# A change to a kernel

A Trainium2 kernel in Tile for eight cores. Each change is traced through the code before it is run; then its result is given, and at the end why.

## The inputs

From the reference program:

~~~python
D_MODEL = 2048
BATCH = 1
SEQ = 256
DEPTH = 1
CHUNK = 64
PLE_DIM = 256
ATT_HEAD_DIM = 64
ATT_HEADS = D_MODEL // ATT_HEAD_DIM
ATT_KV_HEADS = ATT_HEADS // 8
WINDOW = 128
WIN_CHUNKS = WINDOW // CHUNK
ROPE_THETA = 10000.0
ATT_WIDTH = ATT_HEADS * ATT_HEAD_DIM
ATT_KV_WIDTH = ATT_KV_HEADS * ATT_HEAD_DIM
DN_KEY_DIM = 128
DN_VAL_DIM = 128
DN_HEADS = D_MODEL // DN_VAL_DIM
DN_QK_WIDTH = DN_HEADS * DN_KEY_DIM
DN_V_WIDTH = DN_HEADS * DN_VAL_DIM
DN_CONV_CH = 2 * DN_QK_WIDTH + DN_V_WIDTH
CONV_WIDTH = 4
D_FF = ((8 * D_MODEL + 3 * 256 - 1) // (3 * 256)) * 256
IN_SPLITS = (ATT_WIDTH, ATT_KV_WIDTH, ATT_KV_WIDTH, DN_QK_WIDTH, DN_QK_WIDTH, DN_V_WIDTH,
             DN_V_WIDTH, DN_HEADS, DN_HEADS, D_MODEL, D_MODEL)
IN_IS_VALUE = (False, False, True, False, False, True, False, False, False, False, False)
IN_WIDTH = sum(IN_SPLITS)
LN_EPS = 1e-5
RMS_EPS = 1e-6
L2_EPS = 1e-6
DEEPNORM_ALPHA = (2.0 * DEPTH) ** 0.25
~~~

The reference program's inputs, by name, type and shape, before any split over the cores:

~~~text
x: bfloat16 [1, 256, 2048]
p: bfloat16 [1, 1, 256, 256]
w_in: bfloat16 [1, 2048, 14880]
b_in: bfloat16 [1, 14880]
att_sinks: bfloat16 [1, 32]
dn_conv_w: bfloat16 [1, 4, 6144]
dn_a_log: bfloat16 [1, 16]
dn_dt_bias: bfloat16 [1, 16]
dn_norm_g: bfloat16 [1, 128]
w_br_att: bfloat16 [1, 2048, 2048]
w_br_dn: bfloat16 [1, 2048, 2048]
w_out: bfloat16 [1, 2048, 2048]
ln_mix_g: bfloat16 [1, 2048]
ln_mix_b: bfloat16 [1, 2048]
w_ffn_gate: bfloat16 [1, 2048, 5632]
w_ffn_up: bfloat16 [1, 2048, 5632]
w_ffn_down: bfloat16 [1, 5632, 2048]
w_ple_gate: bfloat16 [1, 2048, 2048]
b_ple_gate: bfloat16 [1, 2048]
w_ple_proj: bfloat16 [1, 256, 2048]
ln_ffn_g: bfloat16 [1, 2048]
ln_ffn_b: bfloat16 [1, 2048]
~~~

## The kernel

This version passes the check below. Parts that the changes do not touch are left out, as marked.

~~~python
from contextlib import ExitStack
import ml_dtypes
import numpy as np
import concourse.bass as bass
from concourse import mybir
F32 = mybir.dt.float32
BF = mybir.dt.bfloat16
ALU = mybir.AluOpType
AF = mybir.ActivationFunctionType
AX = mybir.AxisListType
ALPHA = 2.0**0.25
C8 = ("core_a", "core_b", "hbm")
AQ, AK, AV, DQ, DK, DV, DZ, DB, DA, GA, GB = (
# ... lines 14 to 31 left out
CB = {}
def _consts():
    bf = ml_dtypes.bfloat16
    parts = []
    def put(name, a):
        a = np.asarray(a, np.float32)
        full = np.zeros((128, a.shape[1]), np.float32)
        if a.shape[0] == 64:
            a = np.concatenate([a, a], axis=0)
        full[: a.shape[0]] = a
        CB[name] = (sum(p.shape[1] for p in parts), a.shape[0], a.shape[1])
        parts.append(full)
    perm = np.zeros((128, 128))
    for m in range(128):
        if m % 64 < 32:
            perm[m + 32, m] = -1.0
# ... lines 48 to 53 stand in the diff
        m = ((i[:, None] // b) % 2 == 0) & (i[None, :] // b == i[:, None] // b + 1)
        put("mask%d" % b, m)
    d = np.arange(128) % 32
    ang = np.arange(256, dtype=np.float32)[None, :] * (
        np.float32(10000.0) ** (-d.astype(np.float32) / 32.0))[:, None]
    put("cos", np.cos(ang))
    put("sin", np.sin(ang))
    ahi = np.float32(bf(2 * ALPHA))
    alo = np.float32(2 * ALPHA) - ahi
    put("ahi", np.eye(128) * ahi)
    put("alo", np.eye(128) * alo)
    cb = np.concatenate(parts, axis=1).astype(bf)
    u = (i[:, None] <= i[None, :]).astype(np.float32)
    ls = (i[:, None] > i[None, :]).astype(np.float32)
    cf = np.concatenate([u, ls, np.ones((64, 128), np.float32)], axis=1)
    e32 = np.zeros((128, 32), np.float32)
    e32[:32] = np.eye(32)
    cf = np.concatenate([np.concatenate([cf, cf], axis=0), e32], axis=1)
    i2 = np.concatenate([np.eye(64), np.eye(64)], axis=0)
    ci = np.concatenate([np.eye(128), np.ones((128, 128)), i2], axis=1).astype(bf)
    return cb, cf, ci
def kernel(tc, ins, outs):
    with ExitStack() as es:
        _kernel(tc, ins, outs, es)
def _kernel(tc, ins, outs, es_):
    nc = tc.nc
    pid = nc.partition_id()
# ... lines 81 to 84 left out
    x = ins["x"][0]
    w_in = ins["w_in"][0]
    b_in = ins["b_in"]
    out = outs[0][0]
    V, A, P, PE = nc.vector, nc.scalar, nc.gpsimd, nc.tensor
    def bc(ap, shape):
        return ap.to_broadcast(shape)
    enter = es_.enter_context
    wp = enter(tc.sbuf_pool(name="w", bufs=1))
    gp = enter(tc.sbuf_pool(name="g", bufs=1))
    sp = enter(tc.sbuf_pool(name="s", bufs=1))
    pp = enter(tc.psum_pool(name="ps", bufs=1))
    def PS(shape, dt=F32, tag="a"):
        return pp.tile(shape, dt, name="ps" + tag, tag=tag, bufs={"c": 4, "f": 2, "a": 2}[tag])
    def S(shape, dt, name):
        return sp.tile(shape, dt, name=name)
    bA = gp.tile([128, 4096], BF, name="bA")
    G = gp.tile([128, 12288], BF, name="G")
    st_g = gp.tile([8, 2, 512], BF, name="st_g")
    fs_g = gp.tile([128, 2, 8, 2], F32, name="fs_g")
# ... lines 105 to 111 stand in the diff
    dnb = G[:, 0:4096].rearrange("p (a r f) -> p a r f", a=2, r=8)
    merb = G[:, 4096:8192].rearrange("p (a r f) -> p a r f", a=2, r=8)
    act0 = G[:, 0:6144].rearrange("p (r f) -> p r f", r=8)
    act1 = G[:, 6144:12288].rearrange("p (i r f) -> p i r f", i=3, r=8)
    def scratch(i, dt, parts, a):
        v = G[0:parts, 8192 + i * 512:8192 + (i + 1) * 512]
        if dt == F32:
            v = v.bitcast(F32)
        return v.rearrange("p (a b) -> p a b", a=a)
    def scratch2(i):
        return G[:, 4096 + i * 256:4096 + (i + 1) * 256].rearrange("p (a b) -> p a b", a=4)
    si = iter(cc.sems)
    def gather(dst, src, pat="R p f -> S p R f"):
        sem = next(si)
        inc = cc.remote_dma_broadcast_einops(dst, src, remote_sem=sem, repeat=pat)
        cc.wait_inc(sem, inc, acquire=[dst])
    ep_ctx = tc.sbuf_pool(name="early", bufs=1)
    ea_ = ep_ctx.__enter__()
    def E(shape, dt, name, tag=None, bufs=None):
        kw = {} if tag is None else dict(tag=tag, bufs=bufs or 1)
        return ea_.tile(shape, dt, name=name, **kw)
    ci = S([128, 320], BF, "ci")
    A.dma_start(out=ci[:], in_=ci_d[:, :])
    cb = S([128, cb_np.shape[1]], BF, "cb")
    cf = S([128, 288], F32, "cf")
    nc.scalar.preload_act_table_set("natural_log_exp_and_others")
    wft = wp.tile([128, 16, 2, 256], BF, name="wft")
    xr = x.rearrange("(t p) c -> p t c", p=128)
    xsl = []
    for q in range(4):
        xs = wft[:, 2 * q:2 * q + 2].rearrange("p a z b -> p (a z b)").rearrange("p (t c) -> p t c", t=2)
        nc.sync.dma_start(out=xs, in_=xr[:, :, q * 512:(q + 1) * 512])
        xsl.append(xs)
    def C(name):
        o, p, n = CB[name]
        return cb[:p, o:o + n]
    o256 = pid * 256
# ... lines 149 to 155 stand in the diff
    bbias = S([32, 1], BF, "bbias")
    A.dma_start(out=bbias[:], in_=b_in[0, DB:DB + 32].rearrange("(p o) -> p o", o=1), allow_slow_non_contiguous=True)
    alog = S([128, 2], BF, "alog")
    A.dma_start(out=alog[:], in_=ins["dn_a_log"][:, :].to_broadcast([128, 2]))
    dtb = S([128, 2], BF, "dtb")
    A.dma_start(out=dtb[:], in_=ins["dn_dt_bias"][:, :].to_broadcast([128, 2]))
    A.dma_start(out=cf[:], in_=cf_d[:, :])
    half = S([128, 4], F32, "half")
    P.memset(half[:], 0.5)
    nhalf = S([128, 2], F32, "nhalf")
    P.memset(nhalf[:], -0.5)
    xc = E([128, 6, 260], BF, "xc")
    P.memset(xc[:, :, 0:3], 0.0)
    qbd = E([128, 2, 4, 2, 64], BF, "qbd")
    P.memset(qbd[:], 0.0)
    eps2 = S([128, 2], F32, "eps2")
    P.memset(eps2[:, 0:1], 4e-6 * 4e-6 * 128)
    ident, ones, idd = ci[:, 0:128], ci[:, 128:256], ci[:, 256:320]
    U, Ls, ones_f = cf[:, 0:64], cf[:, 64:128], cf[:, 128:256]
    xT = E([128, 16, 256], BF, "xT")
    for q in range(4):
        tp = PS([128, 4, 256], BF, "c")
        for k in range(4):
            for t in range(2):
                PE.transpose(tp[:, k, t * 128:(t + 1) * 128], xsl[q][:, t, k * 128:(k + 1) * 128], ident)
        V.tensor_copy(xT[:, q * 4:q * 4 + 2, :], tp[:, 0:2])
        A.copy(xT[:, q * 4 + 2:q * 4 + 4, :], tp[:, 2:4])
    def wtile(cols, name):
        return wp.tile([128, 16, cols], BF, name=name, tag="w8", bufs=9)
    def wload(t, src, c0, n, pieces=1):
        r = src.rearrange("(k p) c -> p k c", p=128)
        st = 16 // pieces
        for i in range(pieces):
            nc.sync.dma_start(out=t[:, i * st:(i + 1) * st, c0:c0 + n], in_=r[:, i * st:(i + 1) * st, :])
    def wcols(base, n, mul=None):
        off = base + (o256 if mul is None else mul)
# ... lines 192 to 199 stand in the diff
    wdq = wtile(256, "wdq")
# ... lines 201 to 215 stand in the diff
    nc.sync.dma_start(out=rows2[24:40, :], in_=ins["ln_mix_b"][0].rearrange("(k c) -> k c", c=128))
    nc.sync.dma_start(out=rows2[40:42, :], in_=ins["ln_mix_g"][0, bass.ds(o256, 256)].rearrange("(j c) -> j c", j=2))
    nc.sync.dma_start(out=rows2[42:44, :], in_=ins["ln_mix_b"][0, bass.ds(o256, 256)].rearrange("(j c) -> j c", j=2))
    sink = S([128, 2], BF, "sink")
    for hh in range(2):
        nc.sync.dma_start(
            out=sink[hh * 64:(hh + 1) * 64, :],
            in_=ins["att_sinks"][0, :].rearrange("(j h) -> h j", h=2)[hh:hh + 1, :].to_broadcast([64, 2]),
            allow_slow_non_contiguous=True)
    wga = wtile(256, "wga")
# ... lines 226 to 233 stand in the diff
    wload(wbrd, ins["w_br_dn"][0], 0, 256)
    wpp = wp.tile([128, 2, 256], BF, name="wpp")
    nc.sync.dma_start(out=wpp[:], in_=ins["w_ple_proj"][0].rearrange("(k p) c -> p k c", p=128))
    pls = E([128, 2, 256], BF, "pls")
    nc.sync.dma_start(out=pls[:], in_=ins["p"][0, 0].rearrange("(t p) c -> p t c", p=128))
    bpg = S([1, 256], BF, "bpg")
    nc.sync.dma_start(out=bpg[:], in_=ins["b_ple_gate"][:, :])
    lng = S([128, 256], BF, "lng")
    lnb = S([128, 256], BF, "lnb")
    nc.sync.dma_start(out=lng[:], in_=ins["ln_ffn_g"][:, :].to_broadcast([128, 256]))
    nc.sync.dma_start(out=lnb[:], in_=ins["ln_ffn_b"][:, :].to_broadcast([128, 256]))
    wout = wtile(256, "wout")
    wload(wout, ins["w_out"][0], 0, 256)
    wfg, wfu = ins["w_ffn_gate"][0], ins["w_ffn_up"][0]
    wg01 = wtile(256, "wg01")
    wload(wg01, wfg[:, 0:256], 0, 256)
    wu01 = wtile(256, "wu01")
# ... lines 251 to 257 stand in the diff
    wload(wu23, wfu[:, 256:512], 0, 256)
    wpg = wtile(256, "wpg")
    wload(wpg, ins["w_ple_gate"][0], 0, 256)
    pr1 = S([128, 32], F32, "pr1")
    tp = PS([128, 32], BF)
    PE.transpose(tp[:], rows1[:], ident[0:32, 0:32])
    V.tensor_copy(pr1[:], tp[:])
    def projF(w, pair):
        ps = PS([128, 2, 256], tag="f")
        for j in range(pair):
            for k in range(16):
                PE.matmul(ps[:, j, :], lhsT=w[:, k, j * 128:(j + 1) * 128], rhs=xT[:, k, :],
                          start=(k == 0), stop=(k == 15))
        return ps
    def ba_stage():
        bat = PS([32, 256])
        for k in range(16):
            PE.matmul(bat[:], lhsT=wba[:, k, :], rhs=xT[:, k, :], start=(k == 0), stop=(k == 15))
        A.activation(ba[:], bat[:], AF.Identity, bias=bbf[:])
# ... lines 277 to 280 left out
        for z in (1, 0):
            for h in range(2):
                V.tensor_copy(bal[hp[h], z], bap[hp[h], :, bass.ds(pid * 2 + (h + 16 * z), 1)].rearrange("p c o -> p (c o)"))
    hp = (slice(0, 64), slice(64, 128))
# ... lines 285 to 287 left out
    bal = E([128, 2, 4], F32, "bal")
    sm = E([128, 16, 4], F32, "sm")
    def M(i):
        return sm[:, i, :]
    def MB(i, n):
        return bc(sm[:, i, :].unsqueeze(2), [128, 4, n])
    ck = E([128, 2, 256], BF, "ck")
    cv = E([128, 2, 256], BF, "cv")
    cq = E([128, 2, 256], BF, "cq")
    def conv_stage(w, seg, dst):
        diag = E([128, 8, 128], BF, "diag", "diag", 2)
        for j in range(2):
            for t in range(4):
                r = 8 + 6 * t + 2 * seg + j
                V.tensor_scalar(out=diag[:, j * 4 + t, :], in0=ident, scalar1=pr1[:, r:r + 1], scalar2=None, op0=ALU.mult)
        ps = projF(w, 2)
        for j in range(2):
            A.activation(xc[:, seg * 2 + j, 3:259], ps[:, j, :], AF.Identity, bias=pr1[:, seg * 2 + j:seg * 2 + j + 1])
        cp = PS([128, 2, 256])
        for j in range(2):
            for t in range(4):
                PE.matmul(cp[:, j, :], lhsT=diag[:, j * 4 + t, :], rhs=xc[:, seg * 2 + j, t:t + 256], start=(t == 0), stop=(t == 3))
# ... lines 310 to 316 stand in the diff
        V.tensor_copy(adx[hp[h], 1:2], dtb[hp[h], h:h + 1])
    ea = E([128, 1], F32, "ea")
    A.activation(ea[:], adx[:, 0:1], AF.Exp)
    ba_stage()
    V.tensor_scalar(out=M(0), in0=bal[:, 1], scalar1=adx[:, 1:2], scalar2=None, op0=ALU.add)
    A.activation(M(1), M(0), AF.Abs)
    A.activation(M(2), M(1), AF.Exp, scale=-1.0)
    ln_i = A.activation(M(3), M(2), AF.Ln, bias=1.0)
# ... lines 325 to 331 stand in the diff
    P.tensor_tensor(out=gS, in0=bc(Ls.unsqueeze(1), [128, 4, 64]), in1=gb_, op=ALU.mult)
    P.tensor_tensor(out=gU, in0=bc(U.unsqueeze(1), [128, 4, 64]), in1=gb_, op=ALU.mult)
    ep = PS([128, 4, 64], tag="c")
    gp3 = PS([128, 16], tag="c")
    for h in range(2):
# ... lines 337 to 342 left out
    P.memset(gz[:], 0.0)
    for h in range(2):
        P.tensor_copy(gz[hp[h], h, :], g[hp[h]])
    PE.matmul(gp3[:, 8:16], lhsT=ones_f, rhs=gz[:].rearrange("p a b -> p (a b)"), start=True, stop=True)
    D = E([128, 4, 64], F32, "D")
    A.activation(D[:], ep[:], AF.Exp)
    eg = E([128, 16], F32, "eg")
    A.activation(eg[:], gp3[:], AF.Exp)
    dch = eg[:, 8:16]
    sq = E([128, 2, 256], BF, "sq")
    A.activation(sq[:], ck[:], AF.Square)
    ssk = PS([128, 4])
    for h in range(2):
        for c in range(4):
            PE.matmul(ssk[hp[h], c:c + 1], lhsT=sq[:, h, c * 64:(c + 1) * 64], rhs=ones[:, 0:1], start=True, stop=True)
    V.tensor_scalar(out=M(7), in0=ssk[:], scalar1=4e-6, scalar2=None, op0=ALU.add)
    V.reciprocal(M(8), M(7))
    V.tensor_scalar(out=M(9), in0=M(6), scalar1=1.0, scalar2=0.5, op0=ALU.add, op1=ALU.mult)
    V.tensor_tensor(out=M(10), in0=M(9), in1=M(8), op=ALU.mult)
    V.tensor_tensor(out=D[:], in0=D[:], in1=MB(10, 64), op=ALU.mult)
    gk = PS([128, 4, 64], tag="c")
    for h in range(2):
        for c in range(4):
            cs = slice(c * 64, (c + 1) * 64)
            PE.matmul(gk[hp[h], c, :], lhsT=ck[:, h, cs], rhs=ck[:, h, cs], start=True, stop=True)
    N = E([128, 4, 64], BF, "N", "NP", 1)
    V.tensor_tensor(out=N[:], in0=gk[:], in1=D[:], op=ALU.mult)
    Nb = {}
    for n_, b in enumerate((1, 2, 4, 8, 16, 32)):
        Nb[b] = scratch2(n_)
        (V if b <= 2 else P).tensor_tensor(out=Nb[b], in0=N[:], in1=bc(C("mask%d" % b).unsqueeze(1), [128, 4, 64]), op=ALU.mult)
# ... lines 374 to 380 left out
    V.tensor_tensor(out=X_[:], in0=bc(idd.unsqueeze(1), [128, 4, 64]), in1=Nb[1], op=ALU.subtract)
# ... lines 382 to 384 left out
    A.copy(T_[:], tps[:])
    for b in (2, 4, 8, 16, 32):
# ... lines 387 to 389 left out
        A.copy(Z[:], zp[:])
# ... lines 391 to 398 left out
        V.tensor_tensor(out=X2[:], in0=X_[:], in1=xp[:], op=ALU.subtract)
        X_, T_ = X2, T2
    def tokT(src, dst):
        tpp = PS([128, 4, 128])
        for h in range(2):
            for c in range(4):
                PE.matmul(tpp[hp[h], c, :], lhsT=src[:, h, c * 64:(c + 1) * 64], rhs=ident, start=True, stop=True)
        A.copy(dst, tpp[:])
    V.tensor_scalar(out=M(11), in0=M(7), scalar1=0.25, scalar2=None, op0=ALU.mult)
    V.tensor_tensor(out=M(13), in0=M(10), in1=eg[:, 4:8], op=ALU.mult)
    kT = scratch(2, BF, 128, 4)
    tokT(ck, kT)
    kd = E([128, 4, 128], BF, "kd")
    kTe = scratch(4, BF, 128, 4)
    P.tensor_tensor(out=kTe, in0=kT, in1=bc(eg[:, 0:4].unsqueeze(2), [128, 4, 128]), op=ALU.mult)
    P.tensor_tensor(out=M(12), in0=M(11), in1=half[:], op=ALU.pow)
    P.tensor_tensor(out=kd[:], in0=kT, in1=MB(13, 128), op=ALU.mult)
    P.tensor_tensor(out=D[:], in0=D[:], in1=bc(U.unsqueeze(1), [128, 4, 64]), op=ALU.mult)
# ... lines 417 to 420 left out
    P.tensor_tensor(out=vTs, in0=vT, in1=MB(12, 128), op=ALU.mult)
# ... lines 422 to 430 left out
    for h in range(2):
        for c in range(4):
            cs = slice(c * 64, (c + 1) * 64)
            PE.matmul(kq[hp[h], c, :], lhsT=ck[:, h, cs], rhs=cq[:, h, cs], start=True, stop=True)
    PT = E([128, 4, 64], BF, "PT", "NP", 1)
    V.tensor_tensor(out=PT[:], in0=kq[:], in1=D[:], op=ALU.mult)
    qd = E([128, 2, 4, 64], BF, "qd")
    P.tensor_tensor(out=qd[:].rearrange("p h c t -> p (h c) t"), in0=cq[:].rearrange("p h (c t) -> p (h c) t", c=4), in1=egr[:], op=ALU.mult)
# ... lines 439 to 455 left out
    for h in range(2):
        V.tensor_copy(Sb[:, 0, h, :], s1[h][:, 0, :])
        A.copy(Mt[:, h:4:2, :], s1[h][:, 1:3, :])
# ... lines 459 to 462 left out
    A.copy(Sf[:, 0, :], s1[0][:, 0, :])
    A.copy(Sf[:, 1, :], s1[1][:, 0, :])
    for h in range(2):
        V.scalar_tensor_tensor(out=Sb[:, 1, h, :], in0=Sf[:, h, :], scalar=dch[:, h * 4 + 1:h * 4 + 2], in1=sps[h][:], op0=ALU.mult, op1=ALU.add)
    for h in range(2):
        V.scalar_tensor_tensor(out=Sf[:, h, :], in0=Sf[:, h, :], scalar=dch[:, h * 4 + 1:h * 4 + 2], in1=sps[h][:], op0=ALU.mult, op1=ALU.add)
    qp = [PS([128, 3, 64]) for _ in range(2)]
    for h in range(2):
        for c in (1, 2, 3):
            PE.matmul(qp[h][:, c - 1, :], lhsT=nw[hp[h], c, :], rhs=PT[hp[h], c, :], start=True, stop=True)
        V.tensor_tensor(out=Qe[:, h:6:2, :], in0=qp[h][:], in1=qd[:, h, 1:4, :], op=ALU.add)
# ... lines 474 to 477 left out
    for h in range(2):
        V.scalar_tensor_tensor(out=Sb[:, 2, h, :], in0=Sf[:, h, :], scalar=dch[:, h * 4 + 2:h * 4 + 3], in1=sps2[h][:], op0=ALU.mult, op1=ALU.add)
    pr2 = S([128, 44], F32, "pr2")
    tp = PS([128, 44], BF)
    PE.transpose(tp[:], rows2[:], ident[0:44, 0:44])
    V.tensor_copy(pr2[:], tp[:])
    def flat(t):
        return t[:].rearrange("p a b -> p (a b)")
    zbb = S([128, 4], F32, "zbb")
    V.tensor_scalar(out=zbb[:, 0:2], in0=pr1[:, 6:8], scalar1=0.5, scalar2=None, op0=ALU.mult)
    V.tensor_scalar(out=zbb[:, 2:4], in0=pr1[:, 6:8], scalar1=pr2[:, 7:8], scalar2=None, op0=ALU.mult)
    zps = projF(wdz, 2)
    zb = E([128, 2, 256], F32, "zb", "f2", 2)
    zt = E([128, 2, 256], F32, "zt", "th", 1)
    for j in range(2):
        A.activation(zt[:, j, :], zps[:, j, :], AF.Tanh, scale=0.5, bias=zbb[:, j:j + 1])
        zb_i = A.activation(zb[:, j, :], zps[:, j, :], AF.Identity, scale=pr2[:, 7:8], bias=zbb[:, 2 + j:3 + j])
    zg = E([128, 2, 256], F32, "zg")
    V.scalar_tensor_tensor(out=zg[:], in0=zt[:], scalar=1.0, in1=zb[:], op0=ALU.add, op1=ALU.mult)
    with tc.issue_after(zb_i.ins):
        lnexp_i = A.preload_act_table_set("natural_log_exp_and_others")
    mine_dn = [S([128, 2, 128], BF, "mine_dn%d" % i) for i in range(2)]
    for hf in range(2):
        ts = slice(hf * 128, hf * 128 + 128)
        osq = E([128, 2, 128], BF, "osq", "osq", 2)
        ops = [PS([128, 128], tag="c") for _ in range(2)]
        for h in range(2):
            for c in (2 * hf, 2 * hf + 1):
# ... lines 506 to 509 left out
            A.activation(osq[:, h], ops[h][:], AF.Square, scale=float(np.sqrt(4.0 / 128)))
        rp = PS([128, 2, 128])
        PE.matmul(rp[:], lhsT=ones, rhs=osq[:], start=True, stop=False)
        PE.matmul(rp[:], lhsT=ones, rhs=sqq[:, :, ts], start=False, stop=True)
        rs = E([128, 2, 128], F32, "rs", "rs", 1)
        with tc.issue_after(lnexp_i.ins):
            A.activation(rs[:], rp[:], AF.Ln, bias=eps2[:, 0:1])
            dn_i = A.activation(rs[:], rs[:], AF.Exp, scale=-0.5)
        V.tensor_tensor(out=rs[:], in0=rs[:], in1=zg[:, :, ts], op=ALU.mult)
# ... lines 519 to 557 stand in the diff
            PE.matmul(scp[:, c, 0:n], lhsT=qbd[:, j, c].rearrange("p a b -> p (a b)"), rhs=kr[:, k0:k0 + n], start=True, stop=True)
        mx = E([128, 4], F32, "mx%d" % j)
        V.tensor_reduce(out=mx[:, 1:4], in_=scp[:, 1:4, :], axis=AX.X, op=ALU.max)
        V.tensor_reduce(out=mx[:, 0:1], in_=scp[:, 0, 0:64], axis=AX.X, op=ALU.max)
        nm = E([128, 4], F32, "nm%d" % j)
        V.tensor_scalar(out=nm[:], in0=mx[:], scalar1=0.125, scalar2=sinkf[:, j:j + 1], op0=ALU.mult, op1=ALU.max)
        V.tensor_scalar(out=nm[:], in0=nm[:], scalar1=-1.0, scalar2=None, op0=ALU.mult)
        es = E([128, 4, 128], F32, "es", "f2", 2)
        sume = E([128, 4], F32, "sume%d" % j)
        for c in range(4):
            n = 64 if c == 0 else 128
            A.activation(es[:, c, 0:n], scp[:, c, 0:n], AF.Exp, scale=0.125, bias=nm[:, c:c + 1], accum_out=sume[:, c:c + 1])
        esk = E([128, 4], F32, "esk%d" % j)
# ... lines 571 to 587 stand in the diff
                PE.matmul(op_[hh * 64:hh * 64 + 64, j, c * 64:(c + 1) * 64], lhsT=vw[0:n, max(0, c - 1), :],
                          rhs=pT[0:n, c, hh * 64:hh * 64 + 64], start=True, stop=True)
    V.tensor_copy(mine_att[:], op_[:])
    gather(bA_att, flat(mine_att))
    gts = []
    hb = S([128, 4], F32, "hb")
    V.tensor_scalar(out=hb[:], in0=pr2[:, 3:7], scalar1=0.5, scalar2=None, op0=ALU.mult)
    for gi, w in enumerate((wga, wgb)):
        gps = projF(w, 2)
        gt = S([128, 2, 256], F32, "gt%d" % gi)
        for j in range(2):
# ... lines 599 to 612 stand in the diff
    for t in range(2):
        for k in range(2):
            PE.matmul(plp[:, t, :], lhsT=plT[:, k, t * 128:(t + 1) * 128], rhs=wpp[:, k, :], start=(k == 0), stop=(k == 1))
    ppj = S([128, 2, 256], F32, "ppj")
    A.copy(ppj[:], plp[:])
    ep_ctx.__exit__(None, None, None)
    lt_ = enter(tc.sbuf_pool(name="late", bufs=1, reuse_waits="tile"))
    def L(shape, dt, name, tag=None, bufs=None):
        kw = {} if tag is None else dict(tag=tag, bufs=bufs or 1)
# ... lines 622 to 663 stand in the diff
        zsq = L([128, 2, 128], BF, "zsq", "zsq", 2)
        A.activation(zsq[:], zm[:, hf], AF.Square)
        stp = PS([1, 256])
        for j in range(2):
            PE.matmul(stp[:, 0:128], lhsT=ones[:, 0:1], rhs=zm[:, hf, j], start=(j == 0), stop=(j == 1))
        for j in range(2):
            PE.matmul(stp[:, 128:256], lhsT=ones[:, 0:1], rhs=zsq[:, j], start=(j == 0), stop=(j == 1))
        sth = L([1, 512], BF, "sth", "sth", 2)
        V.tensor_copy(sth[:, 0:256], stp[:])
        V.tensor_tensor(out=sth[:, 256:512], in0=stp[:], in1=sth[:, 0:256], op=ALU.subtract)
        gather(st_g[:, hf], sth[:], "R p f -> S (R p) f")
    def ln_stage(hf):
        rep = PS([128, 2, 128])
        inv = C("inv")
        PE.matmul(rep[:].rearrange("p a b -> p (a b)"), lhsT=inv, rhs=st_g[:, hf, 0:256], start=True, stop=False)
        i_ = PE.matmul(rep[:].rearrange("p a b -> p (a b)"), lhsT=inv, rhs=st_g[:, hf, 256:512], start=False, stop=True)
        msq = L([128, 128], F32, "msq", "msq", 2)
# ... lines 681 to 693 stand in the diff
    z_stage(0)
    st_stage(0)
    z_stage(1)
    rep0_i, _ = ln_stage(0)
    with tc.issue_after(rep0_i.ins):
        st_stage(1)
    def norm(dst, src, hf, grow, brow):
        def jv(t):
            return t[:].unsqueeze(1).to_broadcast([128, 2, 128])
# ... lines 703 to 710 stand in the diff
    with tc.issue_after(e1_i.ins):
        tanh_i = A.preload_act_table_set("exp_and_others")
    wdr = ins["w_ffn_down"][0].rearrange("(r f) c -> r f c", r=8)
    wd4h = wp.tile([128, 2, 8, 256], BF, name="wd4h", tag="w8", bufs=9)
    wdl = []
# ... lines 716 to 725 stand in the diff
    def pair_out(v, dst):
        v4 = v.rearrange("p (t z) f -> p t z f", t=2)
        th = L([128, 2, 128], F32, "fth", "fth", 2)
        A.activation(th[:], v4[:, :, 0, :], AF.Tanh, scale=0.5)
        s_ = L([128, 2, 128], F32, "fs", "fs", 2)
        V.scalar_tensor_tensor(out=s_[:], in0=th[:], scalar=1.0, in1=v4[:, :, 0, :], op0=ALU.add, op1=ALU.mult)
        V.tensor_tensor(out=dst.rearrange("p (a b) -> p a b", a=2), in0=s_[:], in1=v4[:, :, 1, :], op=ALU.mult)
    def last_out(v, dst):
        ub = L([64, 128], F32, "ub", "ub", 2)
        A.copy(ub[:], v[64:128, 2, :])
        g2 = v[:, 0:3:2, :]
        th = L([128, 2, 128], F32, "fth", "fth", 2)
        A.activation(th[:], g2, AF.Tanh, scale=0.5)
        s_ = L([128, 2, 128], F32, "fs", "fs", 2)
        V.scalar_tensor_tensor(out=s_[:], in0=th[:], scalar=1.0, in1=g2, op0=ALU.add, op1=ALU.mult)
        V.tensor_tensor(out=dst[:, 0:128], in0=s_[:, 0, :], in1=v[:, 1, :], op=ALU.mult)
        V.tensor_tensor(out=dst[0:64, 128:256], in0=s_[0:64, 1, :], in1=ub[:], op=ALU.mult)
# ... lines 743 to 747 left out
    def ffn_mm(bank, grp, n, k, hf):
        if grp < 2:
            p0, m_, w, c0, slot = groups[grp][n]
            lhsT = w[:, k, c0:c0 + m_]
        else:
            lhsT = wft[:, k, n, 64:192] if n < 2 else wft[:, k].rearrange("p z c -> p (z c)")[:, 192:320]
        PE.matmul(bank[:, n, :], lhsT=lhsT, rhs=hT[:, k, hf * 128:(hf + 1) * 128],
                  start=(n == 0 and k == 0), stop=(k == 15), skip_group_check=True)
    banks = [PS([128, 4, 128], tag="c") for _ in range(3)]
    def h0(ks):
        for k in ks:
            for grp in range(3):
                for n in range(len(groups[grp])):
                    ffn_mm(banks[grp], grp, n, k, 0)
    h0(range(4))
    with tc.issue_after(rep1_i.ins):
        h0(range(4, 16))
    for r in range(8):
        norm(hT[:, 2 * r:2 * r + 2, :], bA_h[:, 1, r, :], 1, 8 + 2 * r, 24 + 2 * r)
    for hf in range(2):
        norm(ho[:], zm[:, hf], hf, 40, 42)
    pair_out(banks[0][:], mact[0][:, 0:256])
    pair_out(banks[1][:], mact[0][:, 256:512])
    last_out(banks[2][:], mact[0][:, 512:768])
    gather(act0, mact[0][:])
    for grp in range(3):
        bank = PS([128, 4, 128], tag="f" if grp < 2 else "c")
        for n in range(len(groups[grp])):
            for k in range(16):
# ... lines 777 to 792 stand in the diff
            for nm_ in ("ahi", "alo"):
                PE.matmul(dps[:, j * 128:(j + 1) * 128], lhsT=ho[:, j, t * 128:(t + 1) * 128], rhs=C(nm_),
                          start=first, stop=False, skip_group_check=True)
                first = False
        parts = []
        for f in range(6):
            for r in range(8):
                a_ = act0[:, r, f * 128:(f + 1) * 128] if t == 0 else act1[:, f // 2, r, (f % 2) * 128:(f % 2 + 1) * 128]
                if f < 5:
                    parts.append((a_, wdl[f][:, r, :]))
                else:
                    parts.append((a_[0:64], wd4h[0:64, 1, r, :]))
        for n, (a_, w_) in enumerate(parts):
            PE.matmul(dps[:], lhsT=a_, rhs=w_, start=False, stop=(n == len(parts) - 1), skip_group_check=True)
        with (tc.issue_after(last_v.ins) if t else ExitStack()):
# ... lines 808 to 814 stand in the diff
        tot = L([128, 2], F32, "tot%d" % t)
# ... lines 816 to 827 stand in the diff
~~~

## The check

Each version is built for the chip and then run in the instruction-level simulator with its race detector on. The run must end, and the outputs must be finite and agree with the reference within bounds. A version can fail by a data race, a semaphore race, a deadlock, NaN or inf, wrong values, a read of memory that it has not written, or a refusal by the build. The simulator fills memory that was never written with NaN and refuses most reads of bytes that still belong to an earlier tile. Tile gives a tile its slot at its first write; tiles of one tag take their slots in the order in which the code first writes them, while other ready work may be reordered; a deadlock over slots is found when the kernel is built.

## Change 1, to the kernel above

~~~diff
--- before.py
+++ after.py
@@ -48,6 +48,8 @@
         else:
             perm[m - 32, m] = 1.0
     put("perm", perm)
+    put("dupi", np.concatenate([np.eye(64), np.eye(64)], axis=1))
+    put("dupp", np.concatenate([perm[:64, :64], perm[:64, :64]], axis=1))
     put("inv", np.full((8, 128), 1.0 / 2048))
     i = np.arange(64)
     for b in (1, 2, 4, 8, 16, 32):
@@ -105,7 +107,7 @@
     cc = enter(tc.collective(
         replica_groups=[list(range(8))],
         shared_outs=[bA[:], G[:], st_g[:], fs_g[:]],
-        sems=17,
+        sems=18,
     ))
     bA_att = bA[:].rearrange("p (r f) -> p r f", r=8)
     bA_h = bA[:].rearrange("p (a r f) -> p a r f", a=2, r=8)
@@ -149,7 +151,6 @@
     kvo = (pid // 2) * 64
     rows1 = S([32, 128], BF, "rows1")
     rows2 = S([44, 128], BF, "rows2")
-    barow = S([1, 96], BF, "barow")
     A.dma_start(out=rows1[0:8, :], in_=b_in[0, DQ:DB].rearrange("(s c) -> s c", s=4)[:, bass.ds(o256, 256)].rearrange("s (j c) -> s j c", j=2))
     A.dma_start(out=rows1[8:32, :],
                 in_=ins["dn_conv_w"][0].rearrange("t (s c) -> (t s) c", s=3)[:, bass.ds(o256, 256)].rearrange("a (j c) -> a j c", j=2))
@@ -192,8 +193,8 @@
         return w_in[:, bass.ds(off, n)]
     wba = wp.tile([128, 16, 32], BF, name="wba")
     wdk = wtile(256, "wdk")
+    wload(wba, w_in[:, DB:DB + 32], 0, 32, 1)
     wload(wdk, wcols(DK, 256), 0, 256, 2)
-    wload(wba, w_in[:, DB:DB + 32], 0, 32, 1)
     wdv = wtile(256, "wdv")
     wload(wdv, wcols(DV, 256), 0, 256, 2)
     nc.sync.dma_start(out=cb[:], in_=cb_d[:, :])
@@ -201,15 +202,14 @@
     wload(wdq, wcols(DQ, 256), 0, 256, 2)
     waq = wtile(256, "waq")
     wload(waq, wcols(AQ, 256), 0, 256)
-    wkv = wp.tile([128, 16, 192], BF, name="wkv", tag="w6", bufs=1)
+    wkv = wp.tile([128, 16, 128], BF, name="wkv")
     wload(wkv, wcols(AK, 64, kvo), 0, 64)
-    wload(wkv, wcols(AV, 64, kvo), 128, 64)
+    wload(wkv, wcols(AV, 64, kvo), 64, 64)
     wdz = wtile(256, "wdz")
     wload(wdz, wcols(DZ, 256), 0, 256)
     nc.sync.dma_start(out=rows2[0:2, :], in_=b_in[0, bass.ds(o256 + AQ, 256)].rearrange("(j c) -> j c", j=2))
-    for hh in range(2):
-        nc.sync.dma_start(out=rows2[2:3, hh * 64:(hh + 1) * 64], in_=b_in[:, bass.ds(kvo + AK, 64)])
-    nc.sync.dma_start(out=barow[:, 32:96], in_=b_in[:, bass.ds(kvo + AV, 64)])
+    nc.sync.dma_start(out=rows2[2:3, 0:64], in_=b_in[:, bass.ds(kvo + AK, 64)])
+    nc.sync.dma_start(out=rows2[2:3, 64:128], in_=b_in[:, bass.ds(kvo + AV, 64)])
     nc.sync.dma_start(out=rows2[3:7, :], in_=b_in[0, GA:GA + 4096].rearrange("(s c) -> s c", s=2)[:, bass.ds(o256, 256)].rearrange("s (j c) -> s j c", j=2))
     nc.sync.dma_start(out=rows2[7:8, :], in_=ins["dn_norm_g"][:, :])
     nc.sync.dma_start(out=rows2[8:24, :], in_=ins["ln_mix_g"][0].rearrange("(k c) -> k c", c=128))
@@ -226,8 +226,6 @@
     wload(wga, wcols(GA, 256), 0, 256)
     wgb = wtile(256, "wgb")
     wload(wgb, wcols(GB, 256), 0, 256)
-    xo = E([128, 2, 256], BF, "xo")
-    nc.sync.dma_start(out=xo[:], in_=x[:, bass.ds(o256, 256)].rearrange("(t p) c -> p t c", p=128))
     wbra = wtile(256, "wbra")
     wload(wbra, ins["w_br_att"][0], 0, 256)
     wbrd = wtile(256, "wbrd")
@@ -251,7 +249,6 @@
     wload(wu01, wfu[:, 0:256], 0, 256)
     wload(wft[:, :, 0], wfg[:, 448:704], 0, 256)
     wload(wft[:, :, 1], wfu[:, 448:704], 0, 256)
-    P.tensor_copy(wft[:, :, 1, 0:64], wft[:, :, 1, 192:256])
     wg23 = wtile(256, "wg23")
     wload(wg23, wfg[:, 256:512], 0, 256)
     wu23 = wtile(256, "wu23")
@@ -310,7 +307,6 @@
         th = E([128, 2, 256], F32, "th", "th", 1)
         A.activation(th[:], cp[:], AF.Tanh, scale=0.5)
         V.scalar_tensor_tensor(out=dst[:], in0=th[:], scalar=1.0, in1=cp[:], op0=ALU.add, op1=ALU.mult)
-    conv_stage(wdk, 1, ck)
     adx = E([128, 2], F32, "adx")
     for h in range(2):
         V.tensor_copy(adx[hp[h], 0:1], alog[hp[h], h:h + 1])
@@ -325,7 +321,9 @@
     V.scalar_tensor_tensor(out=M(4), in0=M(0), scalar=0.0, in1=M(3), op0=ALU.max, op1=ALU.add)
     V.tensor_scalar(out=M(5), in0=M(4), scalar1=ea[:], scalar2=-1.0, op0=ALU.mult, op1=ALU.mult)
     g = M(5)
-    A.activation(M(6), bal[:, 0], AF.Tanh, scale=0.5)
+    with tc.issue_after(ln_i.ins):
+        A.activation(M(6), bal[:, 0], AF.Tanh, scale=0.5)
+    conv_stage(wdk, 1, ck)
     gS = scratch(0, F32, 128, 4)
     gU = scratch(1, F32, 128, 4)
     gb_ = bc(g.unsqueeze(2), [128, 4, 64])
@@ -519,39 +517,44 @@
         for h in range(2):
             V.tensor_tensor(out=mine_dn[hf][:, h], in0=rs[:, h], in1=ops[h][:], op=ALU.mult)
         gather(dnb[:, hf], mine_dn[hf][:].rearrange("p a b -> p (a b)"))
-    P.tensor_copy(wkv[:, :, 64:128], wkv[:, :, 0:64])
     psq = projF(waq, 2)
-    qs = E([128, 3, 256], BF, "qs")
+    qs = E([128, 2, 256], BF, "qs")
     for j in range(2):
         A.activation(qs[:, j, :], psq[:, j, :], AF.Identity, bias=pr2[:, j:j + 1])
-    psk = projF(wkv, 1)
-    A.activation(qs[:, 2, :], psk[:, 0, :], AF.Identity, bias=pr2[:, 2:3])
-    vps = PS([128, 3, 64])
+    pskv = PS([128, 256], tag="f")
+    for k in range(16):
+        PE.matmul(pskv[:], lhsT=wkv[:, k, :], rhs=xT[:, k, :], start=(k == 0), stop=(k == 15))
+    kvb = E([128, 256], BF, "kvb")
+    A.activation(kvb[:], pskv[:], AF.Identity, bias=pr2[:, 2:3])
+    krp = PS([128, 2, 256])
+    PE.matmul(krp[:, 0, :], lhsT=C("dupi")[0:64], rhs=kvb[0:64, :], start=True, stop=True)
+    PE.matmul(krp[:, 1, :], lhsT=C("dupp")[0:64], rhs=kvb[0:64, :], start=True, stop=True)
+    vps = PS([128, 3, 64], BF)
     for wi in range(3):
-        for k in range(16):
-            PE.matmul(vps[:, wi, :], lhsT=xT[:, k, wi * 64:wi * 64 + 128], rhs=wkv[:, k, 128:192], start=(k == 0), stop=False)
-        PE.matmul(vps[:, wi, :], lhsT=ones[0:1, :], rhs=barow[:, 32:96], start=False, stop=True)
+        PE.transpose(vps[:, wi, :], kvb[64:128, wi * 64:wi * 64 + 128], ident[64:128, 64:128])
     vw = E([128, 3, 64], BF, "vw")
     A.copy(vw[:], vps[:])
     kr = E([128, 256], BF, "kr")
-    t1 = G[:, 8192:8960].rearrange("p (a b) -> p a b", a=3)
-    t2 = G[:, 11264:12032].rearrange("p (a b) -> p a b", a=3)
-    for (a, n) in ((0, 2), (2, 1)):
-        P.tensor_tensor(out=t1[:, a:a + n], in0=qs[:, a:a + n], in1=bc(C("cos").unsqueeze(1), [128, n, 256]), op=ALU.mult)
-        rp = PS([128, 2, 256])
-        PE.matmul(rp[:, 0:n, :].rearrange("p a b -> p (a b)"), lhsT=C("perm"), rhs=qs[:, a:a + n, :].rearrange("p a b -> p (a b)"), start=True, stop=True)
-        V.tensor_tensor(out=t2[:, a:a + n, :], in0=rp[:, 0:n, :], in1=bc(C("sin").unsqueeze(1), [128, n, 256]), op=ALU.mult)
-    V.tensor_tensor(out=kr[:], in0=t1[:, 2, :], in1=t2[:, 2, :], op=ALU.add)
+    t1 = G[:, 8192:8704].rearrange("p (a b) -> p a b", a=2)
+    t2 = G[:, 11264:11776].rearrange("p (a b) -> p a b", a=2)
+    t3 = G[:, 11776:12288].rearrange("p (a b) -> p a b", a=2)
+    co = CB["cos"][0]
+    V.tensor_tensor(out=t3, in0=krp[:], in1=cb[:, co:co + 512].rearrange("p (a b) -> p a b", a=2), op=ALU.mult)
+    V.tensor_tensor(out=kr[:], in0=t3[:, 0], in1=t3[:, 1], op=ALU.add)
+    P.tensor_tensor(out=t1, in0=qs[:], in1=bc(C("cos").unsqueeze(1), [128, 2, 256]), op=ALU.mult)
+    rp = PS([128, 2, 256])
+    PE.matmul(rp[:].rearrange("p a b -> p (a b)"), lhsT=C("perm"), rhs=qs[:].rearrange("p a b -> p (a b)"), start=True, stop=True)
+    V.tensor_tensor(out=t2, in0=rp[:], in1=bc(C("sin").unsqueeze(1), [128, 2, 256]), op=ALU.mult)
     for hh in range(2):
         ps_ = slice(hh * 64, hh * 64 + 64)
-        V.tensor_tensor(out=qbd[ps_, :, :, hh, :], in0=t1[ps_, 0:2, :].rearrange("p j (c t) -> p j c t", c=4),
-                        in1=t2[ps_, 0:2, :].rearrange("p j (c t) -> p j c t", c=4), op=ALU.add)
+        V.tensor_tensor(out=qbd[ps_, :, :, hh, :], in0=t1[ps_].rearrange("p j (c t) -> p j c t", c=4),
+                        in1=t2[ps_].rearrange("p j (c t) -> p j c t", c=4), op=ALU.add)
     sinkf = E([128, 2], F32, "sinkf")
     V.tensor_copy(sinkf[:], sink[:])
     mine_att = S([128, 2, 256], BF, "mine_att")
     op_ = PS([128, 2, 256], tag="c")
     for j in range(2):
-        scp = PS([128, 4, 128])
+        scp = PS([128, 4, 128], tag="c")
         for c in range(4):
             k0 = max(0, (c - 1) * 64)
             n = 64 if c == 0 else 128
@@ -571,17 +574,17 @@
         A.activation(esk[:], nm[:], AF.Exp, bias=sinkf[:, j:j + 1])
         V.tensor_tensor(out=sume[:], in0=sume[:], in1=esk[:], op=ALU.add)
         V.reciprocal(sume[:], sume[:])
-        pb = E([128, 4, 128], BF, "pb", "pb", 1)
+        pb = E([128, 4, 128], BF, "pb", "pb", 2)
         for c in range(4):
             n = 64 if c == 0 else 128
             V.tensor_scalar(out=pb[:, c, 0:n], in0=es[:, c, 0:n], scalar1=sume[:, c:c + 1], scalar2=None, op0=ALU.mult)
-        pT = E([128, 4, 128], BF, "pT", "pT", 1)
+        pT = E([128, 4, 128], BF, "pT", "pT", 2)
         ptp = PS([128, 4, 128], BF)
         for c in range(4):
             n = 64 if c == 0 else 128
             PE.transpose(ptp[0:n, c, :], pb[:, c, 0:n], ident)
         A.copy(pT[:, 1:4, :], ptp[:, 1:4, :])
-        A.copy(pT[0:64, 0, :], ptp[0:64, 0, :])
+        pT_i = A.copy(pT[0:64, 0, :], ptp[0:64, 0, :])
         for c in range(4):
             n = 64 if c == 0 else 128
             for hh in range(2):
@@ -599,14 +602,12 @@
             with tc.issue_after(dn_i.ins):
                 gt_i = A.activation(gt[:, j, :], gps[:, j, :], AF.Tanh, scale=0.5, bias=hb[:, gi * 2 + j:gi * 2 + j + 1])
         gts.append(gt)
-    xop = PS([128, 2, 256], BF)
+    xoT = S([128, 2, 256], BF, "xoT")
+    P.tensor_copy(xoT[:], xT[:, bass.ds(pid * 2, 2), :])
     ptp2 = PS([128, 2, 256], BF)
     for j in range(2):
         for t in range(2):
-            PE.transpose(xop[:, j, t * 128:(t + 1) * 128], xo[:, t, j * 128:(j + 1) * 128], ident)
             PE.transpose(ptp2[:, j, t * 128:(t + 1) * 128], pls[:, t, j * 128:(j + 1) * 128], ident)
-    xoT = S([128, 2, 256], BF, "xoT")
-    A.copy(xoT[:], xop[:])
     plT = E([128, 2, 256], BF, "plT")
     A.copy(plT[:], ptp2[:])
     plp = PS([128, 2, 256])
@@ -622,42 +623,42 @@
         return lt_.tile(shape, dt, name=name, **kw)
     eps4 = 4e-5
     dum = L([128, 2], F32, "dum")
-    with tc.issue_after(gt_i.ins):
+    with tc.issue_after(gt_i.ins), tc.issue_after(pT_i.ins):
         ln1_i = A.preload_act_table_set("natural_log_exp_and_others")
     eps4t = L([128, 1], F32, "eps4t")
     P.memset(eps4t[:], eps4)
     mact = [L([128, 768], BF, "mact0"), L([128, 768], BF, "mact1")]
     for m_ in mact:
         P.memset(m_[64:128, 640:768], 0.0)
-    yap = PS([128, 2, 256], tag="f")
-    for j in range(2):
-        for k in range(16):
-            PE.matmul(yap[:, j, :], lhsT=wbra[:, k, j * 128:(j + 1) * 128], rhs=bA_att[:, k // 2, (k % 2) * 256:(k % 2 + 1) * 256],
-                      start=(k == 0), stop=(k == 15))
-    m1 = L([128, 2, 256], F32, "m1")
-    V.scalar_tensor_tensor(out=m1[:], in0=gts[0][:], scalar=1.0, in1=yap[:], op0=ALU.add, op1=ALU.mult)
     def contract(wt, src, tag):
         ps = PS([128, 2, 128], tag=tag)
         for j in range(2):
             for k in range(16):
                 PE.matmul(ps[:, j, :], lhsT=wt[:, k, j * 128:(j + 1) * 128],
-                          rhs=src[:, k // 2, (k % 2) * 128:(k % 2 + 1) * 128], start=(k == 0), stop=(k == 15))
+                          rhs=src(k), start=(k == 0), stop=(k == 15))
         return ps
+    m2 = L([128, 2, 256], F32, "m2")
     for hf in range(2):
         ts = slice(hf * 128, hf * 128 + 128)
-        ydp = contract(wbrd, dnb[:, hf], "f")
-        m2 = L([128, 2, 128], F32, "m2", "m2", 2)
+        ydp = contract(wbrd, lambda k: dnb[:, hf, k // 2, (k % 2) * 128:(k % 2 + 1) * 128], "f")
+        V.scalar_tensor_tensor(out=m2[:, :, ts], in0=gts[1][:, :, ts], scalar=1.0, in1=ydp[:], op0=ALU.add, op1=ALU.mult)
+    for hf in range(2):
+        ts = slice(hf * 128, hf * 128 + 128)
+        yap = contract(wbra, lambda k: bA_att[:, k // 2, (k % 2) * 256 + hf * 128:(k % 2) * 256 + hf * 128 + 128], "f")
+        m1 = L([128, 2, 128], F32, "m1", "m1", 2)
         mer = L([128, 2, 128], BF, "mer", "mer", 2)
-        V.scalar_tensor_tensor(out=m2[:], in0=gts[1][:, :, ts], scalar=1.0, in1=ydp[:], op0=ALU.add, op1=ALU.mult)
-        V.tensor_tensor(out=mer[:], in0=m1[:, :, ts], in1=m2[:], op=ALU.add)
+        V.scalar_tensor_tensor(out=m1[:], in0=gts[0][:, :, ts], scalar=1.0, in1=yap[:], op0=ALU.add, op1=ALU.mult)
+        mer_i = V.tensor_tensor(out=mer[:], in0=m1[:], in1=m2[:, :, ts], op=ALU.add)
         gather(merb[:, hf], flat(mer))
+    with tc.issue_after(mer_i.ins):
+        V.tensor_copy(wft[:, :, 1, 0:64], wft[:, :, 1, 192:256])
     zm = L([128, 2, 2, 128], BF, "zm")
     hT = L([128, 16, 256], BF, "hT")
     ho = L([128, 2, 256], BF, "ho")
     rstd, nb = [], []
     def z_stage(hf):
         ts = slice(hf * 128, hf * 128 + 128)
-        mxp = contract(wout, merb[:, hf], "f")
+        mxp = contract(wout, lambda k: merb[:, hf, k // 2, (k % 2) * 128:(k % 2 + 1) * 128], "f")
         V.scalar_tensor_tensor(out=zm[:, hf], in0=xoT[:, :, ts], scalar=2 * ALPHA, in1=mxp[:], op0=ALU.mult, op1=ALU.add)
         gather(bA_h[:, hf], zm[:, hf].rearrange("p a b -> p (a b)"))
     def st_stage(hf):
@@ -681,13 +682,15 @@
         var = L([128, 128], F32, "var", "var", 2)
         r_ = L([128, 128], F32, "rstd%d" % hf)
         n_ = L([128, 128], F32, "nb%d" % hf)
-        A.activation(msq[:], rep[:, 0], AF.Square)
+        mean = L([128, 128], F32, "mean", "mean", 2)
+        V.tensor_copy(mean[:], rep[:, 0])
+        V.tensor_tensor(out=msq[:], in0=mean[:], in1=mean[:], op=ALU.mult)
         V.scalar_tensor_tensor(out=var[:], in0=msq[:], scalar=-1.0, in1=rep[:, 1], op0=ALU.mult, op1=ALU.add)
         V.tensor_scalar(out=var[:], in0=var[:], scalar1=0.0, scalar2=None, op0=ALU.max)
         with tc.issue_after(ln1_i.ins):
             A.activation(var[:], var[:], AF.Ln, bias=eps4t[:])
             e_ = A.activation(r_[:], var[:], AF.Exp, scale=-0.5)
-        V.scalar_tensor_tensor(out=n_[:], in0=r_[:], scalar=-1.0, in1=rep[:, 0], op0=ALU.mult, op1=ALU.mult)
+        V.scalar_tensor_tensor(out=n_[:], in0=r_[:], scalar=-1.0, in1=mean[:], op0=ALU.mult, op1=ALU.mult)
         rstd.append(r_)
         nb.append(n_)
         return i_, e_
@@ -703,8 +706,8 @@
         a = L([128, 2, 128], F32, "lna", "lna", 3)
         V.tensor_tensor(out=a[:], in0=src, in1=jv(rstd[hf]), op=ALU.mult)
         V.tensor_tensor(out=a[:], in0=a[:], in1=jv(nb[hf]), op=ALU.add)
-        for j in range(2):
-            A.activation(dst[:, j, hf * 128:(hf + 1) * 128], a[:, j, :], AF.Identity, scale=pr2[:, grow + j:grow + j + 1], bias=pr2[:, brow + j:brow + j + 1])
+        A.activation(dst[:, 0, hf * 128:(hf + 1) * 128], a[:, 0, :], AF.Identity, scale=pr2[:, grow:grow + 1], bias=pr2[:, brow:brow + 1])
+        P.tensor_scalar(out=dst[:, 1, hf * 128:(hf + 1) * 128], in0=a[:, 1, :], scalar1=pr2[:, grow + 1:grow + 2], scalar2=pr2[:, brow + 1:brow + 2], op0=ALU.mult, op1=ALU.add)
     for r in range(8):
         norm(hT[:, 2 * r:2 * r + 2, :], bA_h[:, 0, r, :], 0, 8 + 2 * r, 24 + 2 * r)
     rep1_i, e1_i = ln_stage(1)
@@ -716,10 +719,10 @@
     for js in ((0, 1), (2, 3)):
         w = wp.tile([128, 2, 8, 256], BF, name="wd%d" % js[0], tag="w8", bufs=9)
         for n, j in enumerate(js):
-            A.copy(w[:, n, 0, 0:1], hT[:, 0, 0:1])
+            P.tensor_copy(w[:, n, 0, 0:1], hT[:, 0, 0:1])
             nc.sync.dma_start(out=w[:, n], in_=wdr[:, j * 128:(j + 1) * 128].rearrange("r p c -> p r c"))
             wdl.append(w[:, n])
-    A.copy(wd4h[:, 0, 0, 0:1], hT[:, 0, 0:1])
+    P.tensor_copy(wd4h[:, 0, 0, 0:1], hT[:, 0, 0:1])
     nc.sync.dma_start(out=wd4h[:, 0], in_=wdr[:, 512:640].rearrange("r p c -> p r c"))
     nc.sync.dma_start(out=wd4h[0:64, 1], in_=wdr[:, 640:704].rearrange("r p c -> p r c"))
     wdl.append(wd4h[:, 0])
@@ -777,16 +780,18 @@
                 ffn_mm(bank, grp, n, k, 1)
         (pair_out if grp < 2 else last_out)(bank[:], mact[1][:, grp * 256:(grp + 1) * 256])
         gather(act1[:, grp], mact[1][:, grp * 256:(grp + 1) * 256])
-    pgp = PS([128, 2, 256])
     for t in range(2):
+        pgp = PS([128, 256])
         for k in range(16):
-            PE.matmul(pgp[:, t, :], lhsT=hT[:, k, t * 128:(t + 1) * 128], rhs=wpg[:, k, :], start=(k == 0), stop=False)
-        PE.matmul(pgp[:, t, :], lhsT=ones[0:1, :], rhs=bpg[:], start=False, stop=True)
-    pth = L([128, 2, 256], F32, "pth")
-    A.activation(pth[:], pgp[:], AF.Tanh, scale=0.5)
-    ple = L([128, 2, 256], F32, "ple")
-    V.scalar_tensor_tensor(out=ple[:], in0=pth[:], scalar=1.0, in1=ppj[:], op0=ALU.add, op1=ALU.mult)
-    for t in range(2):
+            PE.matmul(pgp[:], lhsT=hT[:, k, t * 128:(t + 1) * 128], rhs=wpg[:, k, :], start=(k == 0), stop=False)
+        PE.matmul(pgp[:], lhsT=ones[0:1, :], rhs=bpg[:], start=False, stop=True)
+        pth = L([128, 256], F32, "pth%d" % t)
+        pth_i = A.activation(pth[:], pgp[:], AF.Tanh, scale=0.5)
+        if t:
+            with tc.issue_after(pth_i.ins):
+                ln2_i = A.preload_act_table_set("natural_log_exp_and_others")
+        ple = L([128, 256], F32, "ple%d" % t)
+        V.scalar_tensor_tensor(out=ple[:], in0=pth[:], scalar=1.0, in1=ppj[:, t], op0=ALU.add, op1=ALU.mult)
         dps = PS([128, 256], tag="f")
         first = True
         for j in range(2):
@@ -808,7 +813,7 @@
             yf = L([128, 256], F32, "yf%d" % t)
             fst = L([128, 2], F32, "fst%d" % t)
             ysq = L([128, 256], F32, "ysq%d" % t)
-            V.tensor_tensor(out=yf[:], in0=dps[:], in1=ple[:, t], op=ALU.add)
+            V.tensor_tensor(out=yf[:], in0=dps[:], in1=ple[:], op=ALU.add)
             V.tensor_reduce(out=fst[:, 0:1], in_=yf[:], axis=AX.X, op=ALU.add)
         A.activation(ysq[:], yf[:], AF.Square, scale=float(np.sqrt(2048.0)), accum_out=fst[:, 1:2])
         gather(fs_g[:, t], fst[:])
@@ -816,12 +821,18 @@
         V.tensor_reduce(out=tot[:], in_=fs_g[:, t].rearrange("p r s -> p s r"), axis=AX.X, op=ALU.add)
         l2 = L([128, 4], F32, "l2%d" % t)
         V.scalar_tensor_tensor(out=l2[:, 0:1], in0=tot[:, 0:1], scalar=tot[:, 0:1], in1=tot[:, 1:2], op0=ALU.mult, op1=ALU.subtract)
-        V.tensor_scalar(out=l2[:, 1:2], in0=l2[:, 0:1], scalar1=-1.0 / 2048**2, scalar2=eps4, op0=ALU.mult, op1=ALU.add)
-        V.tensor_scalar(out=l2[:, 1:2], in0=l2[:, 1:2], scalar1=eps4, scalar2=None, op0=ALU.max)
-        P.tensor_tensor(out=l2[:, 2:3], in0=l2[:, 1:2], in1=nhalf[:, 0:1], op=ALU.pow)
+        V.tensor_scalar(out=l2[:, 1:2], in0=l2[:, 0:1], scalar1=-1.0 / 2048**2, scalar2=0.0, op0=ALU.mult, op1=ALU.max)
+        with (tc.issue_after(ln2_i.ins) if t else ExitStack()):
+            if t:
+                A.activation(l2[:, 1:2], l2[:, 1:2], AF.Ln, bias=eps4t[:])
+                A.activation(l2[:, 2:3], l2[:, 1:2], AF.Exp, scale=-0.5)
+            else:
+                P.tensor_tensor(out=l2[:, 1:2], in0=l2[:, 1:2], in1=eps4t[:], op=ALU.add)
+                P.tensor_tensor(out=l2[:, 2:3], in0=l2[:, 1:2], in1=nhalf[:, 0:1], op=ALU.pow)
         V.tensor_scalar(out=l2[:, 3:4], in0=tot[:, 0:1], scalar1=1.0 / 2048, scalar2=None, op0=ALU.mult)
         yn = L([128, 256], BF, "yn%d" % t)
         V.scalar_tensor_tensor(out=yf[:], in0=yf[:], scalar=l2[:, 3:4], in1=lng[:], op0=ALU.subtract, op1=ALU.mult)
         last_v = V.scalar_tensor_tensor(out=yn[:], in0=yf[:], scalar=l2[:, 2:3], in1=lnb[:], op0=ALU.mult, op1=ALU.add)
-        gather(bA_h[:, t], yn[:])
-        nc.sync.dma_start(out=out[t * 128:(t + 1) * 128, :], in_=bA_h[:, t].rearrange("p r c -> p (r c)"))
+        for (a, b) in ((0, 64), (64, 128)) if t else ((0, 128),):
+            gather(bA_h[a:b, t], yn[a:b, :])
+            nc.sync.dma_start(out=out[t * 128 + a:t * 128 + b, :], in_=bA_h[a:b, t].rearrange("p r c -> p (r c)"))
~~~

### Trace

1. Hunks in order.
- Constants: `dupi`, `dupp` (64x128, stacked by `put` to 128 rows), 256 more `cb` columns.
- `sems` 17 to 18.
- `barow` dropped.
- `wba` loaded before `wdk`.
- `wkv` 192 to 128 columns, AV at 64:128; `rows2[2]` holds the K and V biases.
- `xo` dropped; Pool copy in `wft` dropped.
- `conv_stage(wdk, 1, ck)` moved after the gate arithmetic; the tanh of `M(6)` held behind `ln_i`.
- Attention: `pskv`, `kvb`, `krp`, transposed `vps`, `t3` in `G`; `scp` to tag "c".
- `pb`, `pT` to two buffers; `pT_i` named.
- `xoT` from `xT` by a Pool dynamic slice.
- Branch merge: `m2` first, `yap` now per half, `wft` copy on Vector after `mer_i`.
- `ln_stage`: `mean` in SBUF.
- `norm`: second half on Pool; dummy copies on Pool.
- PLE gate split by `t`, `ln2_i`; final LN by Ln/Exp for t=1; last gather split in two.

2. Semaphores. Old gathers: dnb 2, att 1, mer 2, z 2, st 2, act0 1, act1 3, fs 2, out 2, which is 17. The last becomes 1 for t=0 and 2 for t=1, so 18. `sems=18` closes it.

3. Constants. For m<32 `perm[m+32, m] = -1.0`, so `perm[:64,:64]` is the rotation of one head, and `dupp` writes it to both output halves. `C("dupi")[0:64]` and `kvb[0:64]` both start at partition 0. `put("cos")` and `put("sin")` are adjacent with 256 columns each, so `cb[:, co:co + 512]` is cos then sin. `t3[:,0] + t3[:,1]` is k·cos + rot(k)·sin. Values agree.

4. V path. Does the bias still reach V? `rows2[2:3, 64:128]` takes `kvo + AV`, and `bias=pr2[:, 2:3]` is per partition, matching `wkv` columns 64:128. The transposes take `kvb[64:128, ...]` with `ident[64:128, 64:128]`, a true 64x64 identity on the same partitions. Windows are 0:128, 64:192, 128:256. Each output run is 64 bf16, even and word aligned, so the pairwise word writes that the Trainium skill's PSUM page describes land in place. Whether `barow` is named in unprinted lines cannot be seen; every printed reader is removed.

5. PSUM slots. `krp` and `scp` are 2 KiB, one bank each. The two matmuls into `krp` are single groups, so the second start clears bits and not data. Tag "a" is first written `krp`, `vps`, `rp`; the first is freed by the `t3` multiply and the second by the `vw` copy. Tag "c" is written `scp` j=0, `op_`, `scp` j=1: three of four slots. `op_` gets its slot at its first matmul, after `scp` j=0. No cycle appears.

6. Space. `pb`/`pT` add 2 KiB per partition, `mean` 1 KiB and `cb` 512 bytes. `wkv` gives back 2 KiB and `xo` 1 KiB. `m1`, `m2`, `pth` and `ple` keep their totals. Growth is small.

7. `xoT`. `xT[p, k, tok]` holds column k*128+p; the core's columns begin at pid*256, so k = 2·pid and 2·pid+1. Is `xT` alive? `ep_ctx.__exit__` comes later. Both operands are SBUF, legal for Pool.

8. `conv_stage` move. The first reader of `ck` printed after the new place is `A.activation(sq[:], ck[:], AF.Square)`, so it is still written first. `M(6)` is read at `M(9)`, later.

9. `wft` copy. Sources 192:256 of z=1 come from the load; the matmuls that read flattened 192:320 are those of `ffn_mm`, later in code. The order is kept by tracked accesses.

10. Branch merge, overlays. `bA_att = bA "p (r f)"` with r=8 has 512 columns per r; `bA_h[:, 0]` is columns 0:2048 of the same `bA`, which is `bA_att` r=0..3. Who reads `bA_att`, and when may a peer write `bA_h[:, 0]`?
Before: all of `yap` was accumulated into `m1`, and `mer` for hf=0 read `m1`. A core's hf=0 `gather(merb[:, hf], flat(mer))` therefore followed every one of its `bA_att` reads. A peer's `z_stage(0)` needs `merb[:, 0]` from all cores, so its write into `bA_h[:, 0]` was behind those reads.
After: `yap` hf=0 reads `(k % 2) * 256 + 0:128`, `mer` hf=0 goes out, and then `yap` hf=1 reads `(k % 2) * 256 + 128:256`. For k=0..7 that is r=0..3, columns such as 128:256, 384:512 and 1920:2048, all inside `bA_h[:, 0]`.

11. Can the peer get there in time? On core A, `z_stage(0)` contracts `wout` with `merb[:, 0]`, forms `zm[:, 0]` and runs `gather(bA_h[:, hf], ...)`, writing r=A's 256-column block on every core. Its data inputs are `merb[:, 0]`, `xoT` and `wout`. What it has from core B is B's hf=0 message only, and nothing in that message says that B's `yap` hf=1 matmuls have finished reading. A's own `yap` hf=1 is ordered before A's send, because the dst is also a local region; that covers A's copy and not B's.

12. Is there another order? B's hf=1 message would supply it, if A waited for it before sending `zm` half 0. The wait `cc.wait_inc(sem, inc, acquire=[dst])` acquires `merb[:, 1]`, which `z_stage(0)` does not touch; its readers are in `z_stage(1)`. The printed code does not show on which engine the wait or the send runs; if both share one in-order queue, the order would exist by accident. No printed dependency provides it. The att gather precedes both reads and does not help.

13. Correction to any general worry about overlays: `G` closes. `t3` (11776:12288) is consumed by `kr`, hence before the att gather, and peers write `act1` far behind that. `merb[:, 0]` and `dnb` reads precede the z gathers that `act0` depends on.

14. `ln_stage`: the product reads `mean` twice from SBUF, and `var` takes one PSUM input. `norm` on Pool uses SBUF operands and fp32 `pr2` scalars. The dummy copies precede their DMAs on tracked tiles. `ln1_i` behind `gt_i` and `pT_i` uses edges from earlier code only.

15. Tail. `l2` is the variance floored at 0; `eps4t` is added by Ln's bias or by Pool, so the value is as before. `ln2_i` is set at t=1 before its use. The split gather covers 0:64 and 64:128, and each output DMA reads its own rows.

16. Weighing. Values, shapes, slots and semaphore counts close. The one open fault is step 10: splitting `yap` lets a peer's z half 0 overwrite `bA_att` columns still being read for half 1. A detector needs only the missing order, not an unlucky timing. The doubt is the unseen queue of the gather's wait. The forecast is a data race on `bA`.

Verdict before the run: it fails with a data race (chance of passing: 36 in 100).

### Result

The version failed with a data race.

~~~text
concourse.bass_interp.WorkerRaceCondition: Worker process crashed during simulation: 1 (exit code 1), 2 (exit code 1), 3 (exit code 1), 4 (exit code 1), 5 (exit code 1), 6 (exit code 1), 7 (exit code 1), 8 (exit code 1)
Worker 1 raised bass_rust.RaceCondition: Multi-core race on bA_113: prior op issued by core 0, current op issued by core 2 (detected on core 0)
WRITE(bA_113) without proper synchronization with prior op READ(bA_113) which is core 0 PE instruction #1401, but this WRITE is only synchronized with core 0 PE instructions through #1363.
Prior Instruction I-1320 :  PE Matmult out=[dt.float32@psf_1301_set+128:[[256, 128], [1, 128]]] in=[dt.bfloat16@bA_113_set+640:[[4096, 128], [1, 128]], dt.bfloat16@wbra_234_set+640:[[4096, 128], [1, 128]]] start_tensor_calc=False stop_tensor_calc=False tile_size=(128, 128) tile_position=(0, 0) ldweights=False  layer=timed_kernel
Current Instruction I-1378 :  PL RemoteDMABroadcastHostgenTriggerAnt wait:S[DVE_88]>=122 out=[dt.bfloat16@bA_113_set:[[4096, 128], [1, 2048]]] in=[dt.bfloat16@zm_1341_set:[[512, 128], [1, 256]]] contiguous_bytes=512 remote_sem=106 remote_sem_name=collective_5_88 local_sem_update=SyncUpdate(sync_type='semaphore', id=133, ant_name='DMAHOSTGEN2_88', update_mode='sem-add-imm', update_value=16, update_reg=None) src_stride_d=0 src_stride_i=262144 src_stride_j=0 dst_stride_s=512 dst_stride_i=262144 dst_stride_j=0 dim_i=128 dim_j=1 dst_shared=False cce=0 cce_dtype=0 replica_group_size=8 port_peer_only [cut]
Prior Instruction Traceback:
File "kernel.py", line 79, in kernel
_kernel(tc, ins, outs, es)
File "kernel.py", line 647, in _kernel
yap = contract(wbra, lambda k: bA_att[:, k // 2, (k % 2) * 256 + hf * 128:(k % 2) * 256 + hf * 128 + 128], "f")
File "kernel.py", line 637, in contract
PE.matmul(ps[:, j, :], lhsT=wt[:, k, j * 128:(j + 1) * 128],
~~~

## Trying a fix

Step 10 found it: READ #1401 is core 0's half-1 `yap` matmul; the WRITE, I-1378, is core 2's half-0 `zm` broadcast, ordered only through core 0's PE #1363. The repair must put each attention half under its own `bA_h` half, leaving `yap` split.

~~~diff
--- before.py
+++ after.py
@@ -108,7 +108,6 @@
         replica_groups=[list(range(8))],
         shared_outs=[bA[:], G[:], st_g[:], fs_g[:]],
-        sems=18,
+        sems=19,
     ))
-    bA_att = bA[:].rearrange("p (r f) -> p r f", r=8)
     bA_h = bA[:].rearrange("p (a r f) -> p a r f", a=2, r=8)
     dnb = G[:, 0:4096].rearrange("p (a r f) -> p a r f", a=2, r=8)
@@ -552,5 +551,5 @@
     sinkf = E([128, 2], F32, "sinkf")
     V.tensor_copy(sinkf[:], sink[:])
-    mine_att = S([128, 2, 256], BF, "mine_att")
+    mine_att = S([128, 2, 2, 128], BF, "mine_att")
     op_ = PS([128, 2, 256], tag="c")
     for j in range(2):
@@ -591,6 +590,7 @@
                 PE.matmul(op_[hh * 64:hh * 64 + 64, j, c * 64:(c + 1) * 64], lhsT=vw[0:n, max(0, c - 1), :],
                           rhs=pT[0:n, c, hh * 64:hh * 64 + 64], start=True, stop=True)
-    V.tensor_copy(mine_att[:], op_[:])
-    gather(bA_att, flat(mine_att))
+    for hf in range(2):
+        V.tensor_copy(mine_att[:, hf], op_[:, :, hf * 128:(hf + 1) * 128])
+        gather(bA_h[:, hf], mine_att[:, hf].rearrange("p a b -> p (a b)"))
     gts = []
     hb = S([128, 4], F32, "hb")
@@ -645,5 +645,5 @@
     for hf in range(2):
         ts = slice(hf * 128, hf * 128 + 128)
-        yap = contract(wbra, lambda k: bA_att[:, k // 2, (k % 2) * 256 + hf * 128:(k % 2) * 256 + hf * 128 + 128], "f")
+        yap = contract(wbra, lambda k: bA_h[:, hf, k // 2, (k % 2) * 128:(k % 2 + 1) * 128], "f")
         m1 = L([128, 2, 128], F32, "m1", "m1", 2)
         mer = L([128, 2, 128], BF, "mer", "mer", 2)
~~~

Half-0 `yap` now reads only columns 0:2048 and half-1 `yap` only 2048:4096. Each `merb` half is sent after the matching reads, and every `zm` half waits for that `merb` half from all cores, so both overwrites are ordered. The second attention gather brings the count to 19, and `mine_att` keeps its size. The risks are the extra semaphore, an unprinted reader of the old layout, and a later race that this one hid. Chance of passing: 82 in 100.

The patched version passed the check.

The run confirms that the patched version is free of reported races and passes with 19 semaphores; it was not run on a chip. The patch cures the fault and keeps the split `yap`; it gives up only the single attention message, now two. "The repair must put each attention half under its own `bA_h` half" is too strong: finishing every `bA_att` read before the first `mer` send would also supply the order.

## Why change 1 failed

The rule, from the message: a peer's write must be ordered after this core's reads. Before the change one `yap` covered all of `bA_att` and fed `m1`, so no `mer` left a core until every `bA_att` read was done. On a chip likely only the checker objects, since half 1's 32 matmuls compete with a message, 32 further matmuls and a second message; not run.

The trace in hindsight. The forecast was right, by the real cause. Steps 10 and 11 decided it, and both hold.

Step 12 left open the engine on which the wait runs, and step 16 kept that as its doubt, a guess over unseen code. By default `cc.wait_inc` executes nothing; later uses of `merb[:, 1]` wait, and `z_stage(0)` is not one of them, so it gives no accidental order. Step 16's "not an unlucky timing" is borne out: the message names missing synchronisation. No second fault was named, and the patched version passed.

To carry over. When a reduction that reads a shared buffer is split so that part of its result is sent earlier, list the reads left after that send and check that no peer can answer it with a write into the same columns.
